# A change to a kernel

A Trainium2 kernel in Tile. Each change is traced through the code before it is run; then its result is given, and at the end why.

## The inputs

From the reference program:

~~~python
D_MODEL = 1024
BATCH = 1
SEQ = 512
DEPTH = 2
CHUNK = 64
EPS = 1e-6
POOL_WINDOWS = (2, 4, 8, 16)
POOL_GROUP = D_MODEL // 4
POOL_WIDTH = 4 * POOL_GROUP
SGU_LEN = 128
SGU_HEAD_DIM = 128
SGU_WIDTH = D_MODEL
SGU_HEADS = SGU_WIDTH // SGU_HEAD_DIM
GLA_HEADS = 4
GLA_KW = D_MODEL // 2
GLA_VW = D_MODEL
GLA_DK = GLA_KW // GLA_HEADS
GLA_DV = GLA_VW // GLA_HEADS
GLA_RANK = 16
GLA_TAU = 16.0
SB_HEAD_DIM = 128
SB_WIDTH = D_MODEL
SB_HEADS = SB_WIDTH // SB_HEAD_DIM
SB_QBLOCK = 128
EVEN_SIZES = (POOL_WIDTH, SGU_WIDTH, SGU_WIDTH, POOL_WIDTH + SGU_WIDTH)
ODD_SIZES = (GLA_KW, GLA_KW, GLA_VW, GLA_RANK, SB_WIDTH, SB_WIDTH, SB_WIDTH, GLA_VW + SB_WIDTH)
EVEN_IN = sum(EVEN_SIZES)
ODD_IN = sum(ODD_SIZES)
EVEN_MIX = POOL_WIDTH + SGU_WIDTH
ODD_MIX = GLA_VW + SB_WIDTH
N_EVEN = (DEPTH + 1) // 2
N_ODD = DEPTH // 2
kernel_name = "hybrid_pool_sgu_gla_stickbreak_adaln"
_drawn_inputs = setup_inputs
def setup_inputs(seed: int = 0) -> dict:
    key = jax.random.key(seed)
    ks = jax.random.split(key, 20)
    nrm = lambda k, shape, s: jax.random.normal(k, shape, jnp.float32) * s
    return {
        "x": nrm(ks[0], (BATCH, SEQ, D_MODEL), 1.0),
        "c": nrm(ks[1], (BATCH, D_MODEL), 1.0),
        "ada_w": nrm(ks[2], (DEPTH, D_MODEL, 3 * D_MODEL), 0.5 * D_MODEL ** -0.5),
        "ada_b": nrm(ks[3], (DEPTH, 3 * D_MODEL), 0.02),
        "norm_g": 1.0 + nrm(ks[4], (DEPTH, D_MODEL), 0.05),
        "even_in_w": nrm(ks[5], (N_EVEN, D_MODEL, EVEN_IN), D_MODEL ** -0.5),
        "pool_w": nrm(ks[6], (N_EVEN, 4, POOL_GROUP, POOL_GROUP), POOL_GROUP ** -0.5),
        "pool_scale": 1.0 + nrm(ks[7], (N_EVEN, POOL_WIDTH), 0.1),
        "sgu_norm_g": 1.0 + nrm(ks[8], (N_EVEN, SGU_WIDTH), 0.05),
        "sgu_w": nrm(ks[9], (N_EVEN, SGU_HEADS, SGU_LEN, SGU_LEN), SGU_LEN ** -0.5),
        "sgu_b": 1.0 + nrm(ks[10], (N_EVEN, SGU_HEADS, SGU_LEN), 0.1),
        "even_out_w": nrm(ks[11], (N_EVEN, EVEN_MIX, D_MODEL), EVEN_MIX ** -0.5),
        "odd_in_w": nrm(ks[12], (N_ODD, D_MODEL, ODD_IN), D_MODEL ** -0.5),
        "gla_gate_w": nrm(ks[13], (N_ODD, GLA_RANK, GLA_KW), GLA_RANK ** -0.5),
        "gla_gate_b": nrm(ks[14], (N_ODD, GLA_KW), 0.1),
        "gla_norm_g": 1.0 + nrm(ks[15], (N_ODD, GLA_HEADS, GLA_DV), 0.05),
        "odd_out_w": nrm(ks[16], (N_ODD, ODD_MIX, D_MODEL), ODD_MIX ** -0.5),
        "final_g": 1.0 + nrm(ks[17], (D_MODEL,), 0.05),
    }
def setup_inputs(seed=0):
    import zlib
    import numpy as np
    out = dict(_drawn_inputs(seed))
    spreads = {}
    factors = {'pool_scale': 4.38,
     'sgu_norm_g': 8.0,
     'sgu_b': 3.662,
     'gla_gate_b': 8.0,
     'gla_norm_g': 8.0}
    for name, (base, spread) in spreads.items():
        noise = np.random.default_rng([zlib.crc32(name.encode()), seed]).standard_normal(out[name].shape)
        drawn = base * np.exp(spread * noise) if base else spread * noise
        out[name] = __import__('jax').numpy.asarray(drawn.astype(out[name].dtype))
    for name, factor in factors.items():
        out[name] = (out[name] * factor).astype(out[name].dtype)
    return out
~~~

## The kernel

This version passes the check below.

~~~python
from contextlib import ExitStack
import numpy as np
import concourse.bass as bass
import concourse.tile as tile
from concourse import mybir
from concourse._compat import with_exitstack
F32 = mybir.dt.float32
F32R = mybir.dt.float32r
AF = mybir.ActivationFunctionType
ALU = mybir.AluOpType
PSUM = bass.MemoryType.PSUM
D = 1024
S = 512
P = 128
KT = D // P
TB = S // P
EPS = 1e-6
WINDOWS = (2, 4, 8, 16)
GLA_DK = 128
SB_DH = 128
C_NG = (0, 8)
C_AB = (16, 40)
C_PS = 64
C_SG = 72
C_GB = 80
C_GG = 84
N_COLS = 92
Y_ORDER = (tuple(range(8, 16)) + (6, 7, 4, 5, 2, 3, 0, 1), tuple(range(16)))
def pack_inputs(i):
    f = lambda a: np.ascontiguousarray(np.asarray(a))
    col = lambda a: np.asarray(a).reshape(-1, P).T
    def t_tiles(w, c0):
        k = w.shape[0] // (2 * P)
        return w[:, c0:c0 + 512].reshape(k, 2, P, 512).transpose(0, 2, 1, 3).reshape(k, P, 1024)
    def c_tiles(w, c0):
        k = w.shape[0] // (4 * P)
        return w[:, c0:c0 + 256].reshape(k, 4, P, 256).transpose(0, 2, 1, 3).reshape(k, P, 1024)
    ng, ab = np.asarray(i["norm_g"]), np.asarray(i["ada_b"])
    cols = np.concatenate(
        [col(ng[0]), col(ng[1]), col(ab[0]), col(ab[1]), col(i["pool_scale"]), col(i["sgu_norm_g"]),
         col(i["gla_gate_b"]), col(i["gla_norm_g"])], axis=1)
    w0 = np.asarray(i["even_in_w"])[0]
    w1 = np.asarray(i["odd_in_w"])[0]
    o0 = np.asarray(i["even_out_w"])[0].reshape(16, P, D)[list(Y_ORDER[0])].reshape(16 * P, D)
    o1 = np.asarray(i["odd_out_w"])[0].reshape(16, P, D)[list(Y_ORDER[1])].reshape(16 * P, D)
    g0 = 3072
    first = np.concatenate([w0[:, 2048:2560], w0[:, g0 + 1024:g0 + 1280]], axis=1).reshape(KT, P, 768)
    s0 = [t_tiles(w0, 2560)]
    for c in range(4):
        if c:
            s0.append(c_tiles(w0, g0 + 1024 + 256 * c))
        s0.append(c_tiles(w0, 1024 + 256 * c))
    for c in (3, 2, 1, 0):
        s0 += [c_tiles(w0, 256 * c), c_tiles(w0, g0 + 256 * c)]
    g1 = 5136
    s1 = [t_tiles(w1, 1024), t_tiles(w1, 1536)]
    for c in range(2):
        s1 += [c_tiles(w1, 512 + 256 * c), c_tiles(w1, 256 * c)]
    s1 += [t_tiles(w1, 4112), t_tiles(w1, 4624)]
    for c in range(4):
        s1 += [c_tiles(w1, 2064 + 256 * c), c_tiles(w1, 3088 + 256 * c), c_tiles(w1, g1 + 256 * c)]
    s1 += [c_tiles(w1, g1 + 256 * c) for c in range(4, 8)]
    return {
        "x": f(np.asarray(i["x"])[0]),
        "c": f(i["c"]),
        "cols": f(cols),
        "adaT": f(np.asarray(i["ada_w"]).transpose(0, 2, 1).reshape(48, P, D)),
        "wfirst": f(first),
        "w0": f(np.concatenate(s0)),
        "wo0": f(np.concatenate([t_tiles(o0, 0), t_tiles(o0, 512)])),
        "w1": f(np.concatenate(s1)),
        "wo1": f(np.concatenate([t_tiles(o1, 0), t_tiles(o1, 512)])),
        "wglr": f(w1[:, 2048:2064].reshape(KT, P, 16).transpose(1, 0, 2).reshape(P, KT * 16)),
        "poolw": f(np.asarray(i["pool_w"])[0].reshape(4, 2, P, 256).transpose(0, 2, 1, 3).reshape(4, P, 512)),
        "sguw": f(np.asarray(i["sgu_w"])[0].transpose(2, 0, 1).reshape(P, 1024)),
        "sgub": f(np.asarray(i["sgu_b"])[0].reshape(1, 1024)),
        "gatew": f(np.asarray(i["gla_gate_w"])[0]),
        "fg": f(np.asarray(i["final_g"]).reshape(1, D)),
    }
@with_exitstack
def trunk(ctx: ExitStack, tc: tile.TileContext, d, out):
    nc = tc.nc
    V, A, G, T = nc.vector, nc.scalar, nc.gpsimd, nc.tensor
    const = ctx.enter_context(tc.tile_pool(name="const", bufs=1))
    pool = ctx.enter_context(tc.tile_pool(name="work", bufs=1))
    psum = ctx.enter_context(tc.tile_pool(name="psum", bufs=1, space=PSUM))
    uid = [0]
    def nm(s):
        uid[0] += 1
        return f"{s}_{uid[0]}"
    def slot(tag, dt=F32):
        return pool.tile([P, 512], dt, name=nm(tag), tag=tag, bufs=BUFS[tag])
    def big(n):
        return pool.tile([P, D], F32, name=nm(n), tag="big", bufs=BUFS["big"])
    def sm(n="m", w=1):
        return pool.tile([P, w], F32, name=nm(n), tag="sm", bufs=16)
    def bank(tag="mm"):
        return psum.tile([P, 512], F32, name=nm(tag), tag=tag, bufs=MM_BUFS if tag == "mm" else 8 - MM_BUFS)
    ident = const.tile([P, P], F32, name="ident")
    G.memset(ident, 1.0)
    G.affine_select(out=ident, in_=ident, pattern=[[1, P]], compare_op=ALU.is_equal, fill=0.0, base=0,
                    channel_multiplier=-1)
    ones = const.tile([P, P], F32, name="ones")
    G.memset(ones, 1.0)
    tri = const.tile([P, P], F32, name="tri")
    G.affine_select(out=tri, in_=ones, pattern=[[-1, P]], compare_op=ALU.is_ge, fill=0.0, base=-1,
                    channel_multiplier=1)
    ones_r = const.tile([P, P], F32R, name="ones_r")
    tri_r = const.tile([P, P], F32R, name="tri_r")
    eps_c = const.tile([P, 1], F32, name="eps_c")
    G.memset(eps_c, EPS)
    one_c = const.tile([P, 1], F32, name="one_c")
    G.memset(one_c, 1.0)
    mhalf = const.tile([P, 1], F32, name="mhalf")
    G.memset(mhalf, -0.5)
    rcnt = const.tile([P, 16], F32, name="rcnt")
    for t in range(16):
        G.memset(rcnt[:, t:t + 1], float(np.float32(1.0) / np.float32(t + 1)))
    cols = const.tile([P, N_COLS], F32, name="cols")
    sc = big("sc")
    junk = const.tile([P, 512], mybir.dt.bfloat16, name="junk")
    nc.sync.dma_start(out=sc, in_=d["c"].to_broadcast([P, D]))
    x = [const.tile([P, D], F32, name=f"x{t}") for t in range(TB)]
    for t in range(TB):
        nc.sync.dma_start(out=x[t], in_=d["x"][t * P:(t + 1) * P, :])
    nc.sync.dma_start(out=cols, in_=d["cols"])
    A.activation(out=sc, in_=sc, func=AF.Silu)
    h_hi = [const.tile([P, S], F32R, name=f"hhi{k}") for k in range(KT)]
    h_lo = [const.tile([P, S], F32R, name=f"hlo{k}") for k in range(KT)]
    ada = const.tile([P, 48], F32, name="ada")
    gcol = const.tile([P, 16], F32, name="gcol")
    def raw(src, w=1024):
        t = pool.tile([P, 1024], F32, name=nm("raw"), tag="raw", bufs=BUFS["raw"])
        nc.sync.dma_start(out=t[:, :w], in_=src)
        return t
    def ada_block(l, b):
        n = 24 * l + b
        t = raw(d["adaT"][n])
        V.tensor_tensor_reduce(out=t, in0=t, in1=sc, scale=1.0, scalar=cols[:, C_AB[l] + b:C_AB[l] + b + 1],
                               op0=ALU.mult, op1=ALU.add, accum_out=ada[:, n:n + 1])
        if 8 <= b < 16:
            k = b - 8
            V.scalar_tensor_tensor(out=gcol[:, 8 * l + k:8 * l + k + 1], in0=ada[:, n:n + 1], scalar=1.0,
                                   in1=cols[:, C_NG[l] + k:C_NG[l] + k + 1], op0=ALU.add, op1=ALU.mult)
    def split_w(t, w=1024):
        hi = pool.tile([P, 1024], F32R, name=nm("whi"), tag="whi", bufs=BUFS["w"])
        lo = pool.tile([P, 1024], F32R, name=nm("wlo"), tag="wlo", bufs=BUFS["w"])
        A.activation(out=hi[:, :w], in_=t[:, :w], func=AF.Copy)
        V.tensor_tensor(out=lo[:, :w], in0=t[:, :w], in1=hi.bitcast(F32)[:, :w], op=ALU.subtract)
        return hi, lo
    def split_into(hi, lo, src):
        A.activation(out=hi, in_=src, func=AF.Copy)
        V.tensor_tensor(out=lo, in0=src, in1=hi.bitcast(F32), op=ALU.subtract)
    def split_s(src, w=512):
        hi, lo = slot("r", F32R), slot("r", F32R)
        split_into(hi[:, :w], lo[:, :w], src)
        return hi, lo
    def mm3(o, lh, ll, rh, rl, start, stop):
        T.matmul(o, lh, rh, start=start, stop=False)
        T.matmul(o, lh, rl, start=False, stop=False)
        T.matmul(o, ll, rh, start=False, stop=stop)
    fill = []
    def fillers(n):
        for _ in range(min(n, len(fill))):
            fill.pop(0)()
    def stream(src):
        n = [0]
        def nxt():
            n[0] += 1
            return split_w(raw(src[n[0] - 1]))
        return nxt
    def c_unit(nxt, evac):
        ps = [bank(), bank()]
        for kp in range(2):
            hi, lo = nxt()
            for j in range(2):
                for i in range(4):
                    k = 4 * kp + i
                    c = slice(i * 256 + j * P, i * 256 + (j + 1) * P)
                    mm3(ps[j], hi[:, c], lo[:, c], h_hi[k], h_lo[k], k == 0, k == KT - 1)
        for j in range(2):
            evac(j, ps[j])
    def t_unit(tiles, n, left, evac, tbs=range(TB), groups=None):
        ps = {t: bank() for t in tbs}
        held = {}
        for ts, kps in groups or [(tbs, range(n))]:
            for kp in kps:
                if kp not in held:
                    held[kp] = tiles(kp), left(kp)
                (hi, lo), lefts = held[kp]
                for t in ts:
                    for i in range(2):
                        k = 2 * kp + i
                        lh, ll = lefts[i]
                        r = slice((t - tbs[0]) * P, (t - tbs[0] + 1) * P)
                        c = slice(i * 512, (i + 1) * 512)
                        mm3(ps[t], lh[:, r], ll[:, r], hi[:, c], lo[:, c], k == 0, k == 2 * n - 1)
        for t in tbs:
            evac(t, ps[t])
    def h_left(tbs=range(TB)):
        r = slice(tbs[0] * P, (tbs[-1] + 1) * P)
        return lambda kp: [(h_hi[2 * kp + i][:, r], h_lo[2 * kp + i][:, r]) for i in range(2)]
    def y_left(y, tbs):
        r = slice(tbs[0] * P, (tbs[-1] + 1) * P)
        w = len(tbs) * P
        def f(kp):
            if w == 512:
                return [split_s(y[2 * kp + i]) for i in range(2)]
            hi, lo = slot("r", F32R), slot("r", F32R)
            c = [slice(i * w, (i + 1) * w) for i in range(2)]
            for i in range(2):
                split_into(hi[:, c[i]], lo[:, c[i]], y[2 * kp + i][:, r])
            return [(hi[:, c[i]], lo[:, c[i]]) for i in range(2)]
        return f
    def rms_scale(ssq, n, w=1):
        r = sm("rstd", w)
        G.tensor_scalar(out=r, in0=ssq, scalar1=1.0 / n, scalar2=EPS, op0=ALU.mult, op1=ALU.add)
        G.tensor_tensor(out=r, in0=r, in1=mhalf.to_broadcast([P, w]), op=ALU.pow)
        return r
    def normalise(t, ssc):
        n = big("n")
        V.tensor_scalar(out=n, in0=x[t], scalar1=token_rstd(t, ssc), scalar2=None, op0=ALU.mult)
        return n
    def modulate(l, k, tbs, xn):
        w = P * len(tbs)
        r = slice(tbs[0] * P, tbs[0] * P + w)
        ps = bank("aux")
        for i, t in enumerate(tbs):
            T.transpose(ps[:, i * P:(i + 1) * P], xn[t][:, k * P:(k + 1) * P], ident)
        h = slot("silu")
        A.activation(out=h[:, :w], in_=ps[:, :w], func=AF.Identity, scale=gcol[:, 8 * l + k:8 * l + k + 1],
                     bias=ada[:, 24 * l + k:24 * l + k + 1])
        V.tensor_copy(out=h_hi[k][:, r], in_=h[:, :w])
        V.tensor_tensor(out=h_lo[k][:, r], in0=h[:, :w], in1=h_hi[k].bitcast(F32)[:, r], op=ALU.subtract)
    def gate_rows(l):
        g = big("gbc")
        for n in range(2):
            ps = bank("aux")
            for i in range(4):
                c = 24 * l + 16 + 4 * n + i
                t = pool.tile([P, P], F32, name=nm("rep"), tag="diag", bufs=4)
                V.tensor_scalar(out=t, in0=ones, scalar1=ada[:, c:c + 1], scalar2=None, op0=ALU.mult)
                T.transpose(ps[:, i * P:(i + 1) * P], t, ident)
            A.copy(out=g[:, n * 512:(n + 1) * 512], in_=ps)
        return g
    ss = const.tile([P, 32], F32, name="ss")
    def square(src, c):
        A.activation(out=junk, in_=src, func=AF.Square, accum_out=ss[:, c:c + 1])
    def out_proj(wo, y, gbc, ssc, after):
        def evac(n):
            def f(t, ps):
                c = slice(n * 512, (n + 1) * 512)
                u = slot("misc")
                V.tensor_tensor(out=u, in0=ps, in1=gbc[:, c], op=ALU.mult)
                V.tensor_tensor(out=x[t][:, c], in0=x[t][:, c], in1=u, op=ALU.add)
                square(x[t][:, c], ssc + 2 * t + n)
            return f
        t_unit(lambda kp: split_w(raw(wo[kp])), 8, y_left(y, range(TB)), evac(0))
        for tbs in ((0, 1), (2, 3)):
            t_unit(lambda kp: split_w(raw(wo[8 + kp])), 8, y_left(y, tbs), evac(1), tbs)
            after(tbs)
    def token_rstd(t, ssc):
        s = sm("ssum")
        V.tensor_tensor(out=s, in0=ss[:, ssc + 2 * t:ssc + 2 * t + 1], in1=ss[:, ssc + 2 * t + 1:ssc + 2 * t + 2],
                        op=ALU.add)
        return rms_scale(s, D)
    xn = []
    for t in range(TB):
        for n in range(2):
            square(x[t][:, n * 512:(n + 1) * 512], 2 * t + n)
        xn.append(normalise(t, 0))
    def silu_to(dst):
        def f(j, ps):
            dst[j] = slot("silu")
            A.activation(out=dst[j], in_=ps, func=AF.Silu)
        return f
    v_ps = [bank() for _ in range(TB)]
    g_ps = [bank() for _ in range(2)]
    for k in range(KT):
        ada_block(0, 8 + k)
        ada_block(0, k)
        hi, lo = split_w(raw(d["wfirst"][k], 768), 768)
        modulate(0, k, range(TB), xn)
        for t in range(TB):
            r = slice(t * P, (t + 1) * P)
            mm3(v_ps[t], h_hi[k][:, r], h_lo[k][:, r], hi[:, :512], lo[:, :512], k == 0, k == KT - 1)
        for j in range(2):
            c = slice(512 + j * P, 512 + (j + 1) * P)
            mm3(g_ps[j], hi[:, c], lo[:, c], h_hi[k], h_lo[k], k == 0, k == KT - 1)
    V.tensor_copy(out=ones_r, in_=ones)
    V.tensor_copy(out=tri_r, in_=tri)
    v = [big("v") for _ in range(TB)]
    def tok_evac(dst, n, ssc=None):
        c = slice(n * 512, (n + 1) * 512)
        def f(t, ps):
            A.copy(out=dst[t][:, c], in_=ps)
            if ssc is not None:
                square(dst[t][:, c], ssc + 2 * t + n)
        return f
    for t in range(TB):
        tok_evac(v, 0, 8)(t, v_ps[t])
    sg = [None, None]
    for j in range(2):
        silu_to(sg)(j, g_ps[j])
    for b in range(16, 24):
        fill.append(lambda b=b: ada_block(0, b))
    for k in range(KT):
        fill.append(lambda k=k: ada_block(1, 8 + k))
        fill.append(lambda k=k: ada_block(1, k))
    for b in range(16, 24):
        fill.append(lambda b=b: ada_block(1, b))
    sguw, sgub = [slot("kq"), slot("kq")], [slot("kq"), slot("kq")]
    for n in range(2):
        c = slice(n * 512, (n + 1) * 512)
        nc.sync.dma_start(out=sguw[n], in_=d["sguw"][:, c])
        nc.sync.dma_start(out=sgub[n], in_=d["sgub"][:, c].to_broadcast([P, 512]))
        G.affine_select(out=sguw[n], in_=sguw[n], pattern=[[0, 4], [1, P]], compare_op=ALU.is_ge, fill=0.0,
                        base=0, channel_multiplier=-1)
    nxt = stream(d["w0"])
    t_unit(lambda kp: nxt(), 4, h_left(), tok_evac(v, 1, 8))
    for t in range(TB):
        r = token_rstd(t, 8)
        V.tensor_scalar(out=v[t], in0=v[t], scalar1=r, scalar2=None, op0=ALU.mult)
    y = [None] * 16
    for g in range(4):
        if g:
            sg = [None, None]
            c_unit(nxt, silu_to(sg))
            fillers(2)
        zs = [None, None]
        for j in range(2):
            hd = 2 * g + j
            c = slice((hd % 4) * P, (hd % 4 + 1) * P)
            ps = bank("aux")
            for t in range(TB):
                T.matmul(ps[:, t * P:(t + 1) * P], v[t][:, hd * P:(hd + 1) * P], sguw[hd // 4][:, c], start=True,
                         stop=True)
            zs[j] = slot("z")
            V.scalar_tensor_tensor(
                out=zs[j].rearrange("p (t q) -> p t q", t=TB), in0=ps.rearrange("p (t q) -> p t q", t=TB),
                scalar=cols[:, C_SG + hd:C_SG + hd + 1],
                in1=sgub[hd // 4][:, c].unsqueeze(1).to_broadcast([P, TB, P]), op0=ALU.mult, op1=ALU.add)
            G.tensor_tensor(out=zs[j], in0=zs[j], in1=sg[j], op=ALU.mult)
        def u_evac(j, ps):
            t = slot("y")
            V.tensor_tensor(out=t, in0=ps, in1=zs[j], op=ALU.mult)
            y[8 + 2 * g + j] = t
        c_unit(nxt, u_evac)
        fillers(2)
    def pool_prep(g, ps):
        w = WINDOWS[g]
        a = slot("sp")
        A.copy(out=a, in_=ps)
        s, n = a, 1
        while n < w:
            q = slot("z")
            V.tensor_tensor(out=q[:, n:], in0=s[:, n:], in1=s[:, :S - n], op=ALU.add)
            V.tensor_copy(out=q[:, :n], in_=s[:, :n])
            s, n = q, 2 * n
        p = slot("misc")
        V.scalar_tensor_tensor(out=p, in0=s, scalar=1.0 / w, in1=a, op0=ALU.mult, op1=ALU.subtract)
        e = sm("edge", 16)
        V.tensor_tensor(out=e[:, :w - 1], in0=s[:, :w - 1], in1=rcnt[:, :w - 1], op=ALU.mult)
        V.tensor_tensor(out=p[:, :w - 1], in0=e[:, :w - 1], in1=a[:, :w - 1], op=ALU.subtract)
        return split_s(p)
    for g in (3, 2, 1, 0):
        sg, p = [None, None], [None, None]
        def prep(j, ps):
            p[j] = pool_prep(g, ps)
        c_unit(nxt, prep)
        fillers(2)
        c_unit(nxt, silu_to(sg))
        fillers(2)
        pw = slot("kq")
        nc.sync.dma_start(out=pw, in_=d["poolw"][g])
        pwh, pwl = split_s(pw)
        for j in range(2):
            ps = bank("aux")
            for i in range(2):
                c = slice(i * 256 + j * P, i * 256 + (j + 1) * P)
                mm3(ps, pwh[:, c], pwl[:, c], p[i][0], p[i][1], i == 0, i == 1)
            t = slot("y")
            V.scalar_tensor_tensor(out=t, in0=ps, scalar=cols[:, C_PS + 2 * g + j:C_PS + 2 * g + j + 1],
                                   in1=sg[j], op0=ALU.mult, op1=ALU.mult)
            y[2 * g + j] = t
    fillers(len(fill))
    gbc = gate_rows(0)
    def ln1(tbs):
        xn = {t: normalise(t, 16) for t in tbs}
        for k in range(KT):
            modulate(1, k, tbs, xn)
    out_proj(d["wo0"], [y[i] for i in Y_ORDER[0]], gbc, 16, ln1)
    nxt = stream(d["w1"])
    gv = [big("gv") for _ in range(TB)]
    t_unit(lambda kp: nxt(), 4, h_left(), tok_evac(gv, 0), groups=(((0, 1), (0, 1, 2)), ((2, 3), (0, 1, 2)),
                                                                   ((0, 1, 2, 3), (3,))))
    glr_w = pool.tile([P, 1024], F32R, name="glr_w", tag="whi", bufs=BUFS["w"])
    G.memset(glr_w.bitcast(F32), 0.0)
    gl_raw = pool.tile([P, 128], F32, name="gl_raw", tag="diag", bufs=4)
    nc.sync.dma_start(out=gl_raw, in_=d["wglr"])
    gwv = glr_w.rearrange("p (k c) -> p k c", k=KT)
    grv = gl_raw.rearrange("p (k c) -> p k c", k=KT)
    A.activation(out=gwv[:, :, 0:16], in_=grv, func=AF.Copy)
    V.tensor_tensor(out=gwv[:, :, 16:32], in0=grv, in1=gwv[:, :, 0:16].bitcast(F32), op=ALU.subtract)
    gate_w = slot("silu")
    nc.sync.dma_start(out=gate_w[0:16], in_=d["gatew"])
    nc.sync.dma_start(out=gate_w[16:32], in_=d["gatew"])
    ps = bank("aux")
    for k in range(KT):
        T.matmul(ps, gwv[:, k, :], h_hi[k], start=k == 0, stop=False)
        T.matmul(ps, gwv[:, k, :], h_lo[k], start=False, stop=k == KT - 1)
    glr = slot("silu")
    A.copy(out=glr[0:32], in_=ps[0:32])
    def decay(hd):
        ps = bank("aux")
        T.matmul(ps, gate_w[0:32, hd * P:(hd + 1) * P], glr[0:32], start=True, stop=True)
        bias = cols[:, C_GB + hd:C_GB + hd + 1]
        t = slot("misc")
        A.activation(out=t, in_=ps, func=AF.Abs, bias=bias)
        m = slot("misc")
        V.tensor_scalar(out=m, in0=ps, scalar1=bias, scalar2=0.0, op0=ALU.add, op1=ALU.min)
        A.activation(out=t, in_=t, func=AF.Exp, scale=-1.0)
        A.activation(out=t, in_=t, func=AF.Ln, bias=one_c)
        V.tensor_tensor(out=m, in0=m, in1=t, op=ALU.subtract)
        b = slot("misc")
        for n in range(8):
            c = slice(n * 64, (n + 1) * 64)
            V.tensor_tensor_scan(out=b[:, c], data0=ones[:, :64], data1=m[:, c], initial=0.0, op0=ALU.mult,
                                 op1=ALU.add)
        e, ei, kf = slot("z"), slot("z"), slot("sp")
        A.activation(out=e, in_=b, func=AF.Exp, scale=1.0 / 16)
        A.activation(out=ei, in_=b, func=AF.Exp, scale=-1.0 / 16)
        bv = b.rearrange("p (n c) -> p n c", c=64)
        V.tensor_tensor(out=kf.rearrange("p (n c) -> p n c", c=64), in0=bv[:, :, 63:64].to_broadcast([P, 8, 64]),
                        in1=bv, op=ALU.subtract)
        A.activation(out=kf, in_=kf, func=AF.Exp, scale=1.0 / 16)
        return e, ei, kf
    t_unit(lambda kp: nxt(), 4, h_left(), tok_evac(gv, 1))
    pre = tc.keep_in_program_order(A.preload_act_table_set("natural_log_exp_and_others"))
    exps = ExitStack()
    exps.enter_context(tc.issue_after(pre.ins))
    half = lambda t: t.rearrange("p (n b c) -> p n b c", b=2, c=64)
    y = [None] * 16
    for c in range(2):
        dec = [decay(2 * c + j) for j in range(2)]
        k1, k2, k3, qd, qi = ([None, None] for _ in range(5))
        def k_evac(j, ps):
            e, ei, kf = (half(t) for t in dec[j])
            k1[j], k2[j], k3[j] = slot("kq"), slot("kq"), slot("kq")
            a, b, z, q = half(k1[j]), half(k2[j]), half(k3[j]), half(ps)
            V.tensor_tensor(out=a[:, :, 0], in0=q[:, :, 0], in1=ei[:, :, 0], op=ALU.mult)
            V.tensor_tensor(out=a[:, :, 1], in0=q[:, :, 1], in1=kf[:, :, 1], op=ALU.mult)
            V.tensor_tensor(out=b[:, :, 0], in0=q[:, :, 0], in1=kf[:, :, 0], op=ALU.mult)
            V.tensor_tensor(out=b[:, :, 1], in0=q[:, :, 1], in1=ei[:, :, 1], op=ALU.mult)
            V.tensor_tensor(out=z[:, :, 0], in0=b[:, :, 0], in1=e[:, :, 1, 63:64].to_broadcast([P, 4, 64]),
                            op=ALU.mult)
            G.tensor_copy(out=z[:, :, 1], in_=a[:, :, 1])
        c_unit(nxt, k_evac)
        edec = [None, None]
        def q_evac(j, ps):
            e = half(dec[j][0])
            qd[j], qi[j] = slot("r"), slot("r")
            V.scalar_tensor_tensor(out=qd[j], in0=ps, scalar=GLA_DK ** -0.5, in1=dec[j][0], op0=ALU.mult,
                                   op1=ALU.mult)
            a, b = half(qd[j]), half(qi[j])
            G.tensor_copy(out=b[:, :, 0], in_=a[:, :, 0])
            V.tensor_tensor(out=b[:, :, 1], in0=a[:, :, 1], in1=e[:, :, 0, 63:64].to_broadcast([P, 4, 64]),
                            op=ALU.mult)
            edec[j] = sm("edec", 4)
            V.tensor_tensor(out=edec[j], in0=e[:, :, 0, 63], in1=e[:, :, 1, 63], op=ALU.mult)
        c_unit(nxt, q_evac)
        o = [slot("y") for _ in range(4)]
        st = [None, None]
        for p in range(TB):
            r = slice(p * P, (p + 1) * P)
            ps = bank("aux")
            for j in range(2):
                T.matmul(ps[:, j * P:(j + 1) * P], k1[j][:, r], qd[j][:, r], start=True, stop=True)
                T.matmul(ps[:, (2 + j) * P:(3 + j) * P], k2[j][:, r], qd[j][:, r], start=True, stop=True)
            att = pool.tile([P, 2 * P], F32, name=nm("att"), tag="att", bufs=2)
            av = att.rearrange("p (j q) -> p j q", j=2)
            pv = ps.rearrange("p (j q) -> p j q", j=4)
            V.tensor_copy(out=av[:, :, 0:64], in_=pv[:, 0:2, 0:64])
            V.tensor_copy(out=av[:, :, 64:128], in_=pv[:, 2:4, 64:128])
            G.affine_select(out=att, in_=att, pattern=[[0, 2], [1, P]], compare_op=ALU.is_ge, fill=0.0, base=0,
                            channel_multiplier=-1)
            ps = bank("aux")
            for j in range(2):
                for vt in range(2):
                    c0 = j * 256 + vt * P
                    ov = ps[:, (2 * j + vt) * P:(2 * j + vt + 1) * P]
                    T.matmul(ov, gv[p][:, 512 * c + c0:512 * c + c0 + P], att[:, j * P:(j + 1) * P], start=True, stop=p == 0)
                    if p:
                        T.matmul(ov, st[j][:, vt * P:(vt + 1) * P], qi[j][:, r], start=False, stop=True)
            for i in range(4):
                A.copy(out=o[i][:, r], in_=ps[:, i * P:(i + 1) * P])
            if p == TB - 1:
                break
            ps = bank("aux")
            for j in range(2):
                T.transpose(ps[:, j * P:(j + 1) * P], k3[j][:, r], ident)
            kt = pool.tile([P, 2 * P], F32, name=nm("kt"), tag="att", bufs=2)
            V.tensor_copy(out=kt, in_=ps[:, :2 * P])
            ps = bank("aux")
            for j in range(2):
                c0 = j * 256
                T.matmul(ps[:, c0:c0 + 256], kt[:, j * P:(j + 1) * P], gv[p][:, 512 * c + c0:512 * c + c0 + 256], start=True, stop=True)
            for j in range(2):
                new = pool.tile([P, 256], F32, name=nm("st"), tag="st", bufs=4)
                if p:
                    V.scalar_tensor_tensor(out=new, in0=st[j], scalar=edec[j][:, p:p + 1],
                                           in1=ps[:, j * 256:(j + 1) * 256], op0=ALU.mult, op1=ALU.add)
                else:
                    V.tensor_copy(out=new, in_=ps[:, j * 256:(j + 1) * 256])
                st[j] = new
        for j in range(2):
            hd = 2 * c + j
            q0, q1 = slot("misc"), slot("misc")
            A.activation(out=q0, in_=o[2 * j], func=AF.Square)
            A.activation(out=q1, in_=o[2 * j + 1], func=AF.Square)
            V.tensor_tensor(out=q0, in0=q0, in1=q1, op=ALU.add)
            ps = bank("aux")
            T.matmul(ps, ones, q0, start=True, stop=True)
            A.activation(out=q1, in_=ps, func=AF.Ln, scale=1.0 / 256, bias=eps_c)
            A.activation(out=q1, in_=q1, func=AF.Exp, scale=-0.5)
            for vt in range(2):
                i = 2 * hd + vt
                t = o[2 * j + vt]
                V.scalar_tensor_tensor(out=t, in0=t, scalar=cols[:, C_GG + i:C_GG + i + 1], in1=q1, op0=ALU.mult,
                                       op1=ALU.mult)
                y[i] = t
    sv = [big("sv") for _ in range(TB)]
    for n in range(2):
        t_unit(lambda kp: nxt(), 4, h_left(), tok_evac(sv, n))
    PIECES = (((0, 0),), ((0, 1), (384, 3)), ((0, 2),))
    WID = (512, 512, 256)
    def stick(hd, q, k):
        z, sp, sh, sl = [], [], [], []
        for pc, w in zip(PIECES, WID):
            ps = bank("aux")
            for c0, s in pc:
                T.matmul(ps[:, c0:c0 + (TB - s) * P], k[:, s * P:(s + 1) * P], q[:, s * P:], start=True, stop=True)
            zt, spt = slot("z"), slot("sp")
            t = spt
            V.tensor_copy(out=zt[:, :w], in_=ps[:, :w])
            A.activation(out=t[:, :w], in_=ps[:, :w], func=AF.Abs)
            A.activation(out=t[:, :w], in_=t[:, :w], func=AF.Exp, scale=-1.0)
            A.activation(out=t[:, :w], in_=t[:, :w], func=AF.Ln, bias=one_c)
            V.scalar_tensor_tensor(out=spt[:, :w], in0=zt[:, :w], scalar=0.0, in1=t[:, :w], op0=ALU.max, op1=ALU.add)
            V.tensor_tensor(out=zt[:, :w], in0=zt[:, :w], in1=spt[:, :w], op=ALU.subtract)
            for c0, s in pc:
                G.affine_select(out=spt[:, c0:c0 + P], in_=spt[:, c0:c0 + P], pattern=[[1, P]], compare_op=ALU.is_ge,
                                fill=0.0, base=-1, channel_multiplier=-1)
            z.append(zt)
            sp.append(spt)
            if w == 512:
                a, b = split_s(spt)
                sh.append(a)
                sl.append(b)
        s1, s2_ = sp[1], sp[2]
        ra, rb = slot("misc"), slot("misc")
        V.tensor_tensor(out=rb[:, P:2 * P], in0=s1[:, 384:512], in1=s2_[:, P:2 * P], op=ALU.add)
        V.tensor_copy(out=rb[:, 0:P], in_=s2_[:, 0:P])
        V.tensor_copy(out=rb[:, 2 * P:3 * P], in_=s1[:, 384:512])
        V.tensor_tensor(out=ra[:, P:3 * P], in0=rb[:, 0:2 * P], in1=s1[:, P:3 * P], op=ALU.add)
        V.tensor_copy(out=ra[:, 0:P], in_=s1[:, 0:P])
        rah, ral = split_s(ra[:, :384], 384)
        for i, w in enumerate(WID):
            ps = bank("aux")
            if i < 2:
                T.matmul(ps, tri_r, sh[i], start=True, stop=False)
                T.matmul(ps, tri_r, sl[i], start=False, stop=False)
            else:
                T.matmul(ps[:, :w], tri, sp[i][:, :w], start=True, stop=False)
            if i == 0:
                T.matmul(ps[:, P:], ones_r, rah[:, :384], start=False, stop=False)
                T.matmul(ps[:, P:], ones_r, ral[:, :384], start=False, stop=True)
            elif i == 1:
                T.matmul(ps[:, P:3 * P], ones, rb[:, 0:2 * P], start=False, stop=True)
            else:
                T.matmul(ps[:, P:2 * P], ones, rb[:, 2 * P:3 * P], start=False, stop=True)
            zt = z[i]
            V.tensor_tensor(out=zt[:, :w], in0=zt[:, :w], in1=ps[:, :w], op=ALU.subtract)
            A.activation(out=zt[:, :w], in_=zt[:, :w], func=AF.Exp)
            for c1, s in PIECES[i]:
                G.affine_select(out=zt[:, c1:c1 + P], in_=zt[:, c1:c1 + P], pattern=[[1, P]], compare_op=ALU.is_ge,
                                fill=0.0, base=-1, channel_multiplier=-1)
        ps = bank("aux")
        vc = slice(hd * P, (hd + 1) * P)
        order = ((0, z[0][:, 0:512]), (1, z[1][:, 0:384]), (2, z[2][:, 0:256]), (3, z[1][:, 384:512]))
        for s, w in order:
            T.matmul(ps[:, s * P:], sv[s][:, vc], w, start=s == 0, stop=s == 3)
        y[8 + hd] = slot("y")
        return A.copy(out=y[8 + hd], in_=ps)
    def gate_exp(t, ps):
        u = slot("silu")
        A.activation(out=u, in_=ps, func=AF.Abs)
        A.activation(out=u, in_=u, func=AF.Exp, scale=-1.0)
        A.activation(out=u, in_=u, func=AF.Ln, bias=one_c)
        V.scalar_tensor_tensor(out=u, in0=ps, scalar=0.0, in1=u, op0=ALU.min, op1=ALU.subtract)
        V.tensor_tensor(out=t, in0=t, in1=ps, op=ALU.mult)
        A.activation(out=u, in_=u, func=AF.Exp)
        V.tensor_tensor(out=t, in0=t, in1=u, op=ALU.mult)
    for c in range(4):
        q, k = [None, None], [None, None]
        def q_evac(j, ps):
            q[j] = slot("kq")
            A.mul(out=q[j], in_=ps, mul=SB_DH ** -0.5)
        def k_evac(j, ps):
            k[j] = slot("kq")
            A.copy(out=k[j], in_=ps)
        c_unit(nxt, q_evac)
        c_unit(nxt, k_evac)
        for j in range(2):
            last = stick(2 * c + j, q[j], k[j])
        c_unit(nxt, lambda j, ps: gate_exp(y[2 * c + j], ps))
    exps.close()
    def after(f, *a):
        with tc.issue_after(last.ins):
            f(*a)
    for c in range(4, 8):
        sg = [None, None]
        c_unit(nxt, lambda j, ps: after(silu_to(sg), j, ps))
        for j in range(2):
            t = y[2 * c + j]
            G.tensor_tensor(out=t, in0=t, in1=sg[j], op=ALU.mult)
    gbc = gate_rows(1)
    fg = big("fg")
    nc.sync.dma_start(out=fg, in_=d["fg"].to_broadcast([P, D]))
    def final(tbs):
        for t in tbs:
            r = token_rstd(t, 24)
            for n in range(2):
                c = slice(n * 512, (n + 1) * 512)
                V.scalar_tensor_tensor(out=x[t][:, c], in0=x[t][:, c], scalar=r, in1=fg[:, c], op0=ALU.mult,
                                       op1=ALU.mult)
                nc.sync.dma_start(out=out[t * P:(t + 1) * P, c], in_=x[t][:, c])
    out_proj(d["wo1"], [y[i] for i in Y_ORDER[1]], gbc, 24, final)
BUFS = {"big": 5, "y": 16, "kq": 8, "z": 4, "sp": 3, "r": 8, "misc": 3, "silu": 3, "raw": 3, "w": 3}
MM_BUFS = 6
def kernel(**inputs):
    import concourse.bacc as _bacc
    from concourse.bass_utils import run_bass_kernel_spmd as _run
    nc = _bacc.Bacc("TRN2", target_bir_lowering=False, num_devices=1)
    arrays = {f"in_{n}": a for n, a in pack_inputs(inputs).items()}
    aps = {n[3:]: nc.dram_tensor(n, a.shape, mybir.dt.from_np(a.dtype), kind="ExternalInput").ap()
           for n, a in arrays.items()}
    out = nc.dram_tensor("out", (S, D), F32, kind="ExternalOutput").ap()
    with tile.TileContext(nc) as tc:
        trunk(tc, aps, out)
    r = _run(nc, [arrays], core_ids=[0])
    return np.asarray(r.results[0]["out"]).reshape(1, S, D)
~~~

## The check

Each version is built for the chip and then run in the instruction-level simulator with its race detector on. The run must end, and the outputs must be finite and agree with the reference within bounds. A version can fail by a data race, a semaphore race, a deadlock, NaN or inf, wrong values, a read of memory that it has not written, or a refusal by the build. The simulator fills memory that was never written with NaN and refuses most reads of bytes that still belong to an earlier tile. Tile gives a tile its slot at its first write; tiles of one tag take their slots in the order in which the code first writes them, while other ready work may be reordered; a deadlock over slots is found when the kernel is built. The race detector takes semaphore waits and drains, with what follows from them, as order. Queue order serves between TensorE's matmuls and transposes, except in the row-tile case below; on another engine it does not order a compute instruction's write after an earlier compute instruction's read, whatever the distance. It also counts as data races, when nothing orders them, two engines on one PSUM bank and 32-partition quadrant, reads included; two matmuls from different row tiles of one tiling mode into one bank and quadrant; and two Pool instructions in which different Q7 cores both read or both write the same 16 partitions, the cores being counted from each operand's start partition. A wait on an engine's compute instruction covers its earlier compute instructions. Most reads of SBUF or PSUM bytes last written under another tensor's name are refused, padding included.

## Change 1, to the kernel above

~~~diff
--- before.py
+++ after.py
@@ -119,12 +119,18 @@
     cols = const.tile([P, N_COLS], F32, name="cols")
     sc = big("sc")
     junk = const.tile([P, 512], mybir.dt.bfloat16, name="junk")
-    nc.sync.dma_start(out=sc, in_=d["c"].to_broadcast([P, D]))
+    c_row = big("c_row")
+    nc.sync.dma_start(out=c_row[0:1], in_=d["c"])
     x = [const.tile([P, D], F32, name=f"x{t}") for t in range(TB)]
     for t in range(TB):
         nc.sync.dma_start(out=x[t], in_=d["x"][t * P:(t + 1) * P, :])
     nc.sync.dma_start(out=cols, in_=d["cols"])
-    A.activation(out=sc, in_=sc, func=AF.Silu)
+    A.activation(out=c_row[0:1], in_=c_row[0:1], func=AF.Silu)
+    for n in range(2):
+        c = slice(n * 512, (n + 1) * 512)
+        ps = bank("aux")
+        T.matmul(ps, ones[0:1], c_row[0:1, c], start=True, stop=True)
+        V.tensor_copy(out=sc[:, c], in_=ps)
     h_hi = [const.tile([P, S], F32R, name=f"hhi{k}") for k in range(KT)]
     h_lo = [const.tile([P, S], F32R, name=f"hlo{k}") for k in range(KT)]
     ada = const.tile([P, 48], F32, name="ada")
@@ -217,9 +223,9 @@
         G.tensor_scalar(out=r, in0=ssq, scalar1=1.0 / n, scalar2=EPS, op0=ALU.mult, op1=ALU.add)
         G.tensor_tensor(out=r, in0=r, in1=mhalf.to_broadcast([P, w]), op=ALU.pow)
         return r
-    def normalise(t, ssc):
-        n = big("n")
-        V.tensor_scalar(out=n, in0=x[t], scalar1=token_rstd(t, ssc), scalar2=None, op0=ALU.mult)
+    def normalise(t, rstd, n=None):
+        n = n if n is not None else big("n")
+        V.tensor_scalar(out=n, in0=x[t], scalar1=rstd, scalar2=None, op0=ALU.mult)
         return n
     def modulate(l, k, tbs, xn):
         w = P * len(tbs)
@@ -230,7 +236,10 @@
         h = slot("silu")
         A.activation(out=h[:, :w], in_=ps[:, :w], func=AF.Identity, scale=gcol[:, 8 * l + k:8 * l + k + 1],
                      bias=ada[:, 24 * l + k:24 * l + k + 1])
-        V.tensor_copy(out=h_hi[k][:, r], in_=h[:, :w])
+        if l == 0:
+            A.activation(out=h_hi[k][:, r], in_=h[:, :w], func=AF.Copy)
+        else:
+            V.tensor_copy(out=h_hi[k][:, r], in_=h[:, :w])
         V.tensor_tensor(out=h_lo[k][:, r], in0=h[:, :w], in1=h_hi[k].bitcast(F32)[:, r], op=ALU.subtract)
     def gate_rows(l):
         g = big("gbc")
@@ -246,7 +255,7 @@
     ss = const.tile([P, 32], F32, name="ss")
     def square(src, c):
         A.activation(out=junk, in_=src, func=AF.Square, accum_out=ss[:, c:c + 1])
-    def out_proj(wo, y, gbc, ssc, after):
+    def out_proj(wo, y, gbc, ssc, after, mid=lambda: None):
         def evac(n):
             def f(t, ps):
                 c = slice(n * 512, (n + 1) * 512)
@@ -256,8 +265,10 @@
                 square(x[t][:, c], ssc + 2 * t + n)
             return f
         t_unit(lambda kp: split_w(raw(wo[kp])), 8, y_left(y, range(TB)), evac(0))
+        mid()
         for tbs in ((0, 1), (2, 3)):
-            t_unit(lambda kp: split_w(raw(wo[8 + kp])), 8, y_left(y, tbs), evac(1), tbs)
+            t_unit(lambda kp: split_w(raw(wo[8 + kp])), 8, y_left(y, tbs), evac(1), tbs,
+                   ((tbs, range(5)), (tbs[:1], (5, 6, 7)), (tbs[1:], (5, 6, 7))))
             after(tbs)
     def token_rstd(t, ssc):
         s = sm("ssum")
@@ -266,9 +277,13 @@
         return rms_scale(s, D)
     xn = []
     for t in range(TB):
-        for n in range(2):
-            square(x[t][:, n * 512:(n + 1) * 512], 2 * t + n)
-        xn.append(normalise(t, 0))
+        n = big("n")
+        if t % 2 == 0:
+            A.activation(out=n, in_=x[t], func=AF.Square, accum_out=ss[:, t:t + 1])
+        else:
+            V.tensor_tensor_reduce(out=n, in0=x[t], in1=x[t], scale=1.0, scalar=0.0, op0=ALU.mult, op1=ALU.add,
+                                   accum_out=ss[:, t:t + 1])
+        xn.append(normalise(t, rms_scale(ss[:, t:t + 1], D), n))
     def silu_to(dst):
         def f(j, ps):
             dst[j] = slot("silu")
@@ -290,18 +305,23 @@
     V.tensor_copy(out=ones_r, in_=ones)
     V.tensor_copy(out=tri_r, in_=tri)
     v = [big("v") for _ in range(TB)]
-    def tok_evac(dst, n, ssc=None):
+    def tok_evac(dst, n):
         c = slice(n * 512, (n + 1) * 512)
         def f(t, ps):
-            A.copy(out=dst[t][:, c], in_=ps)
-            if ssc is not None:
-                square(dst[t][:, c], ssc + 2 * t + n)
+            if t % 2:
+                V.tensor_copy(out=dst[t][:, c], in_=ps)
+            else:
+                A.copy(out=dst[t][:, c], in_=ps)
         return f
+    def tok_square(dst, n, ssc):
+        for t in range(TB):
+            square(dst[t][:, n * 512:(n + 1) * 512], ssc + 2 * t + n)
     for t in range(TB):
-        tok_evac(v, 0, 8)(t, v_ps[t])
+        tok_evac(v, 0)(t, v_ps[t])
     sg = [None, None]
     for j in range(2):
         silu_to(sg)(j, g_ps[j])
+    tok_square(v, 0, 8)
     for b in range(16, 24):
         fill.append(lambda b=b: ada_block(0, b))
     for k in range(KT):
@@ -317,7 +337,8 @@
         G.affine_select(out=sguw[n], in_=sguw[n], pattern=[[0, 4], [1, P]], compare_op=ALU.is_ge, fill=0.0,
                         base=0, channel_multiplier=-1)
     nxt = stream(d["w0"])
-    t_unit(lambda kp: nxt(), 4, h_left(), tok_evac(v, 1, 8))
+    t_unit(lambda kp: nxt(), 4, h_left(), tok_evac(v, 1))
+    tok_square(v, 1, 8)
     for t in range(TB):
         r = token_rstd(t, 8)
         V.tensor_scalar(out=v[t], in0=v[t], scalar1=r, scalar2=None, op0=ALU.mult)
@@ -363,17 +384,7 @@
         V.tensor_tensor(out=e[:, :w - 1], in0=s[:, :w - 1], in1=rcnt[:, :w - 1], op=ALU.mult)
         V.tensor_tensor(out=p[:, :w - 1], in0=e[:, :w - 1], in1=a[:, :w - 1], op=ALU.subtract)
         return split_s(p)
-    for g in (3, 2, 1, 0):
-        sg, p = [None, None], [None, None]
-        def prep(j, ps):
-            p[j] = pool_prep(g, ps)
-        c_unit(nxt, prep)
-        fillers(2)
-        c_unit(nxt, silu_to(sg))
-        fillers(2)
-        pw = slot("kq")
-        nc.sync.dma_start(out=pw, in_=d["poolw"][g])
-        pwh, pwl = split_s(pw)
+    def pool_out(g, pwh, pwl, p, sg):
         for j in range(2):
             ps = bank("aux")
             for i in range(2):
@@ -383,13 +394,32 @@
             V.scalar_tensor_tensor(out=t, in0=ps, scalar=cols[:, C_PS + 2 * g + j:C_PS + 2 * g + j + 1],
                                    in1=sg[j], op0=ALU.mult, op1=ALU.mult)
             y[2 * g + j] = t
+    prev = None
+    for g in (3, 2, 1, 0):
+        sg, p = [None, None], [None, None]
+        def prep(j, ps):
+            p[j] = pool_prep(g, ps)
+        pw = slot("kq")
+        nc.sync.dma_start(out=pw, in_=d["poolw"][g])
+        pwh, pwl = split_s(pw)
+        c_unit(nxt, prep)
+        fillers(2)
+        if prev:
+            pool_out(*prev)
+        c_unit(nxt, silu_to(sg))
+        fillers(2)
+        prev = g, pwh, pwl, p, sg
+    pool_out(*prev)
     fillers(len(fill))
     gbc = gate_rows(0)
     def ln1(tbs):
-        xn = {t: normalise(t, 16) for t in tbs}
+        xn = {t: normalise(t, token_rstd(t, 16)) for t in tbs}
         for k in range(KT):
             modulate(1, k, tbs, xn)
-    out_proj(d["wo0"], [y[i] for i in Y_ORDER[0]], gbc, 16, ln1)
+    pre = []
+    def preload():
+        pre.append(tc.keep_in_program_order(A.preload_act_table_set("natural_log_exp_and_others")))
+    out_proj(d["wo0"], [y[i] for i in Y_ORDER[0]], gbc, 16, ln1, preload)
     nxt = stream(d["w1"])
     gv = [big("gv") for _ in range(TB)]
     t_unit(lambda kp: nxt(), 4, h_left(), tok_evac(gv, 0), groups=(((0, 1), (0, 1, 2)), ((2, 3), (0, 1, 2)),
@@ -436,9 +466,6 @@
         A.activation(out=kf, in_=kf, func=AF.Exp, scale=1.0 / 16)
         return e, ei, kf
     t_unit(lambda kp: nxt(), 4, h_left(), tok_evac(gv, 1))
-    pre = tc.keep_in_program_order(A.preload_act_table_set("natural_log_exp_and_others"))
-    exps = ExitStack()
-    exps.enter_context(tc.issue_after(pre.ins))
     half = lambda t: t.rearrange("p (n b c) -> p n b c", b=2, c=64)
     y = [None] * 16
     for c in range(2):
@@ -614,7 +641,6 @@
         for j in range(2):
             last = stick(2 * c + j, q[j], k[j])
         c_unit(nxt, lambda j, ps: gate_exp(y[2 * c + j], ps))
-    exps.close()
     def after(f, *a):
         with tc.issue_after(last.ins):
             f(*a)
@@ -630,12 +656,16 @@
     def final(tbs):
         for t in tbs:
             r = token_rstd(t, 24)
-            for n in range(2):
+            V.tensor_tensor(out=x[t][:, 512:], in0=x[t][:, 512:], in1=fg[:, 512:], op=ALU.mult)
+            A.mul(out=x[t][:, :512], in_=x[t][:, :512], mul=r)
+            V.tensor_scalar(out=x[t][:, 512:], in0=x[t][:, 512:], scalar1=r, scalar2=None, op0=ALU.mult)
+            for n, e in ((1, nc.sync), (0, nc.scalar)):
                 c = slice(n * 512, (n + 1) * 512)
-                V.scalar_tensor_tensor(out=x[t][:, c], in0=x[t][:, c], scalar=r, in1=fg[:, c], op0=ALU.mult,
-                                       op1=ALU.mult)
-                nc.sync.dma_start(out=out[t * P:(t + 1) * P, c], in_=x[t][:, c])
-    out_proj(d["wo1"], [y[i] for i in Y_ORDER[1]], gbc, 24, final)
+                e.dma_start(out=out[t * P:(t + 1) * P, c], in_=x[t][:, c])
+    def scale_first():
+        for t in range(TB):
+            V.tensor_tensor(out=x[t][:, :512], in0=x[t][:, :512], in1=fg[:, :512], op=ALU.mult)
+    out_proj(d["wo1"], [y[i] for i in Y_ORDER[1]], gbc, 24, final, scale_first)
 BUFS = {"big": 5, "y": 16, "kq": 8, "z": 4, "sp": 3, "r": 8, "misc": 3, "silu": 3, "raw": 3, "w": 3}
 MM_BUFS = 6
 def kernel(**inputs):
~~~

### Trace

1. Hunks in order.
 - Setup: `c_row` (tag "big") gets one row by DMA and takes Silu. Two K=1 matmuls into "aux" banks and two V copies fill `sc`.
 - `normalise` takes `rstd` and an optional tile.
 - `modulate`: ACT writes `h_hi` when l is 0.
 - `out_proj`: a `mid` hook, and groups for the two-token units (tags "whi", "wlo", "r").
 - Input statistics: full-width squares into `n`, with `ss` columns 0..3.
 - `tok_evac` alternates V and ACT; the squares move to `tok_square`.
 - Pool loop: `pool_out` runs one group late (tags "r", "kq", "silu", "aux", "y").
 - The table preload moves into `mid`, and the `exps` block goes.
 - `final`: the fg multiply is split, with ACT and V scaling and two DMA queues.

2. Setup operands. `d["c"]` is (1, 1024) and `c_row[0:1]` is [1, 1024]. Only that row is read, by Silu and by `c_row[0:1, c]`, so the unwritten 127 partitions are never touched. `ones` is filled by `G.memset(ones, 1.0)` earlier. The matmul is [1,128] by [1,512]: 512 fp32, one bank. Both operands start at partition 0, so there is one row tile. Each half of `sc` is 1.0 times silu(c), and the two copies cover columns 0..1023 before `ada_block` reads them.

3. "big" has five slots. Does a sixth tile lock? First writes go c_row (DMA), sc, n0, n1, n2, n3. With c_row, sc and n0..n2 all live, n3 needs one slot back. c_row's last readers are the two matmuls, which need only `ones` and Silu and nothing from n3. The slot returns, leaving sc plus n0..n3, five in all. n3 is wholly written by its reduction before it is read. The `v` tiles then follow the `n` tiles as before.

4. Statistics. For t=0 and 2, `A.activation(out=n, in_=x[t], func=AF.Square, accum_out=ss[:, t:t+1])` sums 1024 values. For t=1 and 3, `tensor_tensor_reduce` does so with initial value 0.0, the same role that the `cols` scalar has in `ada_block`. `rms_scale(ss[:, t:t+1], D)` divides by 1024. `normalise` then overwrites `n` with x·rstd, an output hazard on one tile that Tile orders. The columns later used start at 8, 16 and 24, so none collide.

5. `modulate` at l=0: the Copy rounds to F32R as `split_into` already does, and V subtracts the bitcast value afterwards. hi plus lo still represents h.

6. `tok_evac`: each v_ps bank has one evacuating engine, and t=1 and 3 on V use different banks from t=0 and 2. `tok_square(v, 0, 8)` fills columns 8, 10, 12, 14 and the second call 9, 11, 13, 15, both before `token_rstd(t, 8)` and before V scales `v` in place. The callers for `gv` and `sv` pass two arguments, which fits the new signature.

7. Pool loop, tag "r", eight slots. g=3 writes pwh and pwl (2) and p hi/lo for both j (4), six live. g=2 writes its pwh and pwl, eight live. Its `prep` then calls `split_s(p)` and needs four more before `pool_out(*prev)` appears in the code. Is that a deadlock?

8. What frees the six are the matmuls of `pool_out(3)`, twelve in two banks. They need pwh, pwl and p of g=3, all written, and two "aux" banks. The code has no other aux first write between, and the two banks before them are each freed by a V read that waits on nothing here. They need no "r" slot and no result of the g=2 prep. TensorE work before them in code is the g=2 prep `c_unit`, which uses two of six mm banks, and its weights do not depend on "r". So even with each engine's work in code order, TensorE reaches them while ACT is held at the split of p. The six slots return, and the four are granted.

9. The same trip on other tags: prep j=0 and j=1 hold two "sp" of three and two "misc" of three while blocked. The "z" tiles (three per prep at w=8) free as the additions proceed. `sg` of g=3 holds two "silu" of three; the next silu unit comes after `pool_out(3)`, whose V reads free them. g=1 and g=0 repeat the count, 6+2 and then 4. The final `pool_out(*prev)` precedes `out_proj`, so all sixteen `y` entries exist when the list is built. `prep` uses its own iteration's `p`, and `pool_out` takes its lists as arguments. The suspicion from step 7 is closed by TensorE's independence of the blocked split.

10. `out_proj` groups with tbs=(0,1): kp 0..4 serve both tokens, then 5,6,7 for t=0 and again for t=1. The held tiles are three whi, three wlo (three slots each) and six "r" of eight. For each t, k runs 0..9 and then 10..15, so `start` at k=0 and `stop` at k=15 fall once per bank. The column slice uses the outer `tbs[0]`, so t=1 reads columns 128..255 of each 256-wide half of the pair tile. For (2,3) the first split waits for the last use of kp=5, which depends on nothing later.

11. Preload. It now stands after the first half of the out projection. The Silus of the even layer precede it in the code and feed `y`; the later ACT work is Copy, Identity, Square, Abs, Exp and Ln until the final Silus, which `after` still queues behind `last.ins`. The Trainium skill states that a pass of the compiler back end puts a load before every activation that needs one. Losing `issue_after(pre.ins)` therefore drops an ordering preference, while data dependencies remain tracked. `pre` is used nowhere else, and `exps.close()` is removed with its creation.

12. `final`. `scale_first` multiplies columns 0..511 by fg after `evac(0)` has added and squared them; the in-place write follows `square`'s read by tracked WAR. `evac(1)` touches only 512..1023. In `final`, `token_rstd(t, 24)` reads sums taken before either fg multiply. V then multiplies the upper half by fg and r, and ACT multiplies the lower half by the [P,1] `r`, a per-partition scale of the kind ScalarE takes. Each half gets fg and r once. `fg` is loaded before `out_proj` runs. The stores from SP and ACT queues read disjoint halves after their writers.

13. Weighing. The riskiest place is the "r" count in the delayed pool group, twelve wanted from eight; it is closed by `mm3(ps, pwh[:, c], pwl[:, c], p[i][0], p[i][1], ...)`, which needs only finished tiles and two free aux banks. The next is n3 in "big", closed by c_row's early release. No race, stale read or changed value was found, so the change is expected to pass. What remains uncertain is the builder's handling of the slot wait and of the moved preload.

Verdict before the run: it passes the check (chance of passing: 85 in 100).

### Result

The version passed the check.

## Why change 1 passed

A near version deadlocked:

~~~text
DeadlockException: Deadlock detected!
Tile rep_394_2072 (needed by I-2073, InstTensorScalarPtr from kernel.py::251) is waiting for a slot of tag 'diag' of pool 'work' (bufs=4); all of that tag's slots are held by rep_389_2058, rep_390_2061, rep_391_2064, rep_392_2067.
Tile r_276_1540 (needed by I-1542, InstActivation from kernel.py::158) is waiting for a slot of tag 'r' of pool 'work' (bufs=8); all of that tag's slots are held by r_224_1322, r_225_1323, r_233_1345, r_234_1346, r_263_1507, r_264_1508, r_271_1527, r_272_1528.
[cut]
~~~

From that version to this one:

~~~diff
--- before.py
+++ after.py
@@ -385,8 +385,5 @@
         V.tensor_tensor(out=p[:, :w - 1], in0=e[:, :w - 1], in1=a[:, :w - 1], op=ALU.subtract)
         return split_s(p)
-    def pool_out(g, p, sg):
-        pw = slot("kq")
-        nc.sync.dma_start(out=pw, in_=d["poolw"][g])
-        pwh, pwl = split_s(pw)
+    def pool_out(g, pwh, pwl, p, sg):
         for j in range(2):
             ps = bank("aux")
@@ -403,4 +400,7 @@
         def prep(j, ps):
             p[j] = pool_prep(g, ps)
+        pw = slot("kq")
+        nc.sync.dma_start(out=pw, in_=d["poolw"][g])
+        pwh, pwl = split_s(pw)
         c_unit(nxt, prep)
         fillers(2)
@@ -409,5 +409,5 @@
         c_unit(nxt, silu_to(sg))
         fillers(2)
-        prev = g, p, sg
+        prev = g, pwh, pwl, p, sg
     pool_out(*prev)
     fillers(len(fill))
~~~

The rule that decides the case comes from the message and the stated slot rule: tag `r` has eight slots, and its tiles are first written in code order.

Here `pwh, pwl = split_s(pw)` stands before `c_unit(nxt, prep)`. At g=3 that gives 2 tiles and prep 4, so six are live. At g=2 its own pair makes eight, and prep's next split must wait. The release is `pool_out(*prev)`: its `mm3(ps, pwh[:, c], pwl[:, c], p[i][0], p[i][1], ...)` for g=3 reads only six tiles that already have slots and asks for no new `r`. Those six then return.

In the near version `pool_out(g, p, sg)` made the pair itself, after g=2's prep. Four tiles from g=3 and four from g=2 filled the tag: the message lists eight holders, r_224, r_225, r_233, r_234 and r_263, r_264, r_271, r_272. r_276 is then `pwh` for g=3: the message names an InstActivation, which fits the Copy in `split_into`, and after r_272 the counter in `nm` gives 273 and 274 to the two raw tiles of `fillers(2)` and 275 to `pw`. The matmuls that would free the first four needed it: a cycle. The `rep_394` wait on `diag` is likely a consequence, since `gate_rows` transposes come later on TensorE. Nothing was built, so no chip is involved.

The trace in hindsight. Steps 7 and 8 decided it: 6 live, 8 with g=2's pair, 12 wanted, released by 3·2·2 = 12 matmuls that ask for no `r` tile. The near run confirms that the order of `split_s(pw)` matters.

Step 9 is false in one place: "hold two "sp" of three ... while blocked". `a` is last read by the edge subtract into `p`, before `split_s(p)`, so a blocked split holds no `sp` tile, only `misc`. The conclusion does not depend on it.

Of the doubts in step 13, the pass settles the slot wait and, for the simulator, the moved preload. Whether that preload costs extra table loads on a chip is not run.

To carry over. When a consumer is delayed by one loop trip, count the live tiles of each tag in first-write order, and check that the delayed consumer, which must free the slots, asks for no new tile of that same tag.
